# A list schedule computed from the traced instructions and pinned as a fixed order on every engine

A Trainium2 kernel in Tile, reviewed for correctness before it was run.

## The reference

~~~python
import math
import jax, jax.numpy as jnp
from jax import lax
import numpy as np
D_MODEL = 1024
BATCH = 1
SEQ = 256
DEPTH = 2
ATT_HEADS = 8
ATT_KV_HEADS = 2
HEAD_DIM = 64
IDX_HEADS = 8
IDX_DIM = 64
TOPK_MAX = 256
Q_BLOCK = 128
ROPE_THETA = 10000.0
RWKV_HEADS = 4
RWKV_HEAD = 64
RWKV_DECAY_LORA = 32
RWKV_A_LORA = 32
RWKV_MV_LORA = 32
RWKV_GATE_LORA = 64
RWKV_GN_EPS = 64e-5
GDN_HEADS = 4
GDN_HEAD = 64
GDN_CONV = 4
GDN_CHUNK = 64
D_FF = 2816
NORM_EPS = 1e-6
ATT_W = ATT_HEADS * HEAD_DIM
KV_W = ATT_KV_HEADS * HEAD_DIM
RWKV_W = RWKV_HEADS * RWKV_HEAD
GDN_W = GDN_HEADS * GDN_HEAD
MIX_W = ATT_W + RWKV_W + GDN_W
ATT_SPLITS = (ATT_W, KV_W, KV_W, IDX_HEADS * IDX_DIM, IDX_DIM, IDX_HEADS)
RWKV_SPLITS = (RWKV_W, RWKV_W, RWKV_W, RWKV_DECAY_LORA, RWKV_A_LORA, RWKV_GATE_LORA)
GDN_SPLITS = (GDN_W, GDN_W, GDN_W, GDN_W, GDN_HEADS, GDN_HEADS)
RWKV_IN = sum(RWKV_SPLITS)
GROUP_SPLITS = (sum(ATT_SPLITS), RWKV_IN, sum(GDN_SPLITS))
IN_W = sum(GROUP_SPLITS)
kernel_name = 'hybrid_dsa_rwkv7_gdn_macaron'
def split_cols(p, sizes):
    offs = [int(o) for o in np.cumsum(sizes)[:-1]]
    return jnp.split(p, offs, axis=-1)
def rms_norm(x, g, eps=NORM_EPS):
    xf = x.astype(jnp.float32)
    y = xf * lax.rsqrt(jnp.mean(xf * xf, axis=-1, keepdims=True) + eps)
    return (y * g.astype(jnp.float32)).astype(x.dtype)
def l2_normalize(x, eps):
    xf = x.astype(jnp.float32)
    return xf * lax.rsqrt(jnp.sum(xf * xf, axis=-1, keepdims=True) + eps)
def rope(x, pos):
    half = x.shape[-1] // 2
    inv = ROPE_THETA ** (-jnp.arange(half, dtype=jnp.float32) / half)
    ang = pos.astype(jnp.float32)[:, None] * inv[None, :]
    cos, sin = jnp.cos(ang)[:, None, :], jnp.sin(ang)[:, None, :]
    xf = x.astype(jnp.float32)
    x1, x2 = xf[..., :half], xf[..., half:]
    return jnp.concatenate([x1 * cos - x2 * sin, x2 * cos + x1 * sin], axis=-1).astype(x.dtype)
def swiglu(h, w_gate, w_up, w_down):
    return (jax.nn.silu(h @ w_gate) * (h @ w_up)) @ w_down
def dsa_attention(pa, q_norm, k_norm):
    B, L, _ = pa.shape
    q, k, v, qi, ki, wi = split_cols(pa, ATT_SPLITS)
    pos = jnp.arange(L)
    q = rope(rms_norm(q.reshape(B, L, ATT_HEADS, HEAD_DIM), q_norm), pos)
    k = rope(rms_norm(k.reshape(B, L, ATT_KV_HEADS, HEAD_DIM), k_norm), pos)
    v = v.reshape(B, L, ATT_KV_HEADS, HEAD_DIM)
    qi = rope(qi.reshape(B, L, IDX_HEADS, IDX_DIM), pos).astype(jnp.float32)
    ki = rope(ki[:, :, None, :], pos)[:, :, 0].astype(jnp.float32)
    wi = wi.astype(jnp.float32) * (IDX_HEADS ** -0.5 * IDX_DIM ** -0.5)
    n_sel = min(TOPK_MAX, L // 4)
    n_blk = L // Q_BLOCK
    rep = ATT_HEADS // ATT_KV_HEADS
    scale = HEAD_DIM ** -0.5
    def to_blocks(a):
        return a.reshape(B, n_blk, Q_BLOCK, *a.shape[2:]).swapaxes(0, 1)
    def block(args):
        qb, qib, wib, tb = args
        logits = jnp.einsum('bqhd,bsd->bqhs', qib, ki)
        score = jnp.einsum('bqhs,bqh->bqs', jax.nn.relu(logits), wib)
        score = jnp.where(pos[None, None, :] <= tb[None, :, None], score, -jnp.inf)
        _, idx = lax.top_k(score, n_sel)
        valid = idx <= tb[None, :, None]
        ks = jax.vmap(lambda kb, ib: kb[ib])(k, idx).astype(jnp.float32)
        vs = jax.vmap(lambda vb, ib: vb[ib])(v, idx)
        qg = qb.reshape(B, Q_BLOCK, ATT_KV_HEADS, rep, HEAD_DIM).astype(jnp.float32)
        s = jnp.einsum('bqgrd,bqkgd->bqgrk', qg, ks) * scale
        s = jnp.where(valid[:, :, None, None, :], s, -jnp.inf)
        p = jax.nn.softmax(s, axis=-1).astype(vs.dtype)
        o = jnp.einsum('bqgrk,bqkgd->bqgrd', p, vs)
        return o.reshape(B, Q_BLOCK, ATT_W)
    out = lax.map(block, (to_blocks(q), to_blocks(qi), to_blocks(wi), pos.reshape(n_blk, Q_BLOCK)))
    return out.swapaxes(0, 1).reshape(B, L, ATT_W).astype(pa.dtype)
def rwkv7_scan(r, w, k, v, a, b):
    B, L, H, N = r.shape
    def step(S, inp):
        rt, wt, kt, vt, at, bt = inp
        sa = jnp.einsum('bhij,bhj->bhi', S, at)
        S = S * wt[:, :, None, :] + sa[..., None] * bt[:, :, None, :] + vt[..., None] * kt[:, :, None, :]
        return S, jnp.einsum('bhij,bhj->bhi', S, rt)
    xs = tuple(jnp.moveaxis(t, 1, 0) for t in (r, w, k, v, a, b))
    _, y = lax.scan(step, jnp.zeros((B, H, N, N), jnp.float32), xs)
    return jnp.moveaxis(y, 0, 1)
def rwkv7_time_mix(pb, mu, w0, w_up, a0, a_up, g_up, k_k, k_a, r_k, gn_w, gn_b, v_first, v0, v_down, v_up):
    dt = pb.dtype
    B, L, _ = pb.shape
    hb = pb.astype(jnp.float32)
    prev = jnp.pad(hb, ((0, 0), (1, 0), (0, 0)))[:, :-1]
    hb = hb + (prev - hb) * mu
    r, k, v, wd, ad, gd = split_cols(hb, RWKV_SPLITS)
    heads = lambda t: t.reshape(B, L, RWKV_HEADS, RWKV_HEAD)
    w_log = -jax.nn.softplus(-(w0 + jnp.tanh(wd) @ w_up)) - 0.5
    decay = jnp.exp(-jnp.exp(w_log))
    a = jax.nn.sigmoid(a0 + ad @ a_up)
    g = jax.nn.sigmoid(gd) @ g_up
    kk = l2_normalize(heads(k * k_k), 1e-12)
    k = k * (1.0 + (a - 1.0) * k_a)
    if v_first is None:
        v_first = v
    else:
        v = v + (v_first - v) * jax.nn.sigmoid(v0 + (v @ v_down) @ v_up)
    rh, kh, vh = heads(r), heads(k), heads(v)
    y = rwkv7_scan(rh, heads(decay), kh, vh, -kk, kk * heads(a))
    mean = jnp.mean(y, axis=-1, keepdims=True)
    var = jnp.mean(jnp.square(y - mean), axis=-1, keepdims=True)
    y = ((y - mean) * lax.rsqrt(var + RWKV_GN_EPS)).reshape(B, L, RWKV_W) * gn_w + gn_b
    bonus = jnp.sum(rh * kh * r_k, axis=-1, keepdims=True) * vh
    y = (y + bonus.reshape(B, L, RWKV_W)) * g
    return y.astype(dt), v_first
def causal_dwconv(x, w):
    C = x.shape[-1]
    return lax.conv_general_dilated(x, w[:, None, :], window_strides=(1,), padding=[(w.shape[0] - 1, 0)],
                                    dimension_numbers=('NWC', 'WIO', 'NWC'), feature_group_count=C)
def chunk_gated_delta_rule(q, k, v, g, beta):
    B, L, H, Dk = q.shape
    Dv = v.shape[-1]
    C = GDN_CHUNK
    n = L // C
    chunks = lambda t: t.reshape(B, n, C, H, t.shape[-1]).transpose(0, 3, 1, 2, 4)
    q, k, v = chunks(q), chunks(k), chunks(v)
    beta = beta.reshape(B, n, C, H).transpose(0, 3, 1, 2)
    g = jnp.cumsum(g.reshape(B, n, C, H).transpose(0, 3, 1, 2), axis=-1)
    incl = jnp.tril(jnp.ones((C, C), bool))
    strict = jnp.tril(jnp.ones((C, C), bool), -1)
    decay = jnp.exp(jnp.where(incl, g[..., :, None] - g[..., None, :], -jnp.inf))
    kb = k * beta[..., None]
    lower = jnp.where(strict, jnp.einsum('bhncd,bhnsd->bhncs', kb, k) * decay, 0.0)
    rhs = jnp.concatenate([v * beta[..., None], kb * jnp.exp(g)[..., None]], axis=-1)
    sol = lax.linalg.triangular_solve(jnp.eye(C, dtype=jnp.float32) + lower, rhs,
                                      left_side=True, lower=True, unit_diagonal=True)
    u, wk = sol[..., :Dv], sol[..., Dv:]
    intra = jnp.where(incl, jnp.einsum('bhncd,bhnsd->bhncs', q, k) * decay, 0.0)
    def step(S, inp):
        qc, kc, uc, wc, gc, ac = inp
        v_new = uc - jnp.einsum('bhck,bhkv->bhcv', wc, S)
        o = jnp.einsum('bhck,bhkv->bhcv', qc * jnp.exp(gc)[..., None], S) + jnp.einsum('bhcs,bhsv->bhcv', ac, v_new)
        g_last = gc[..., -1]
        S = S * jnp.exp(g_last)[..., None, None] + jnp.einsum(
            'bhck,bhcv->bhkv', kc * jnp.exp(g_last[..., None] - gc)[..., None], v_new)
        return S, o
    xs = tuple(jnp.moveaxis(t, 2, 0) for t in (q, k, u, wk, g, intra))
    _, o = lax.scan(step, jnp.zeros((B, H, Dk, Dv), jnp.float32), xs)
    return o.transpose(1, 0, 3, 2, 4).reshape(B, L, H, Dv)
def gated_deltanet(pc, conv_w, a_log, dt_bias, o_norm):
    dt = pc.dtype
    B, L, _ = pc.shape
    q, k, v, z, b_in, a_in = split_cols(pc.astype(jnp.float32), GDN_SPLITS)
    qkv = jax.nn.silu(causal_dwconv(jnp.concatenate([q, k, v], axis=-1), conv_w.astype(jnp.float32)))
    q, k, v = jnp.split(qkv, 3, axis=-1)
    heads = lambda t: t.reshape(B, L, GDN_HEADS, GDN_HEAD)
    q = l2_normalize(heads(q), 1e-6) * (GDN_HEAD ** -0.5)
    k = l2_normalize(heads(k), 1e-6)
    beta = jax.nn.sigmoid(b_in)
    g = -jnp.exp(a_log.astype(jnp.float32)) * jax.nn.softplus(a_in + dt_bias)
    o = chunk_gated_delta_rule(q, k, heads(v), g, beta)
    o = rms_norm(o, o_norm) * jax.nn.silu(heads(z))
    return o.reshape(B, L, GDN_W).astype(dt)
def setup_inputs(seed: int = 0) -> dict:
    key = jax.random.key(seed)
    ks = iter(jax.random.split(key, 40))
    nrm = lambda shape, s: jax.random.normal(next(ks), shape, jnp.float32) * s
    uni = lambda shape, lo, hi: jax.random.uniform(next(ks), shape, jnp.float32, lo, hi)
    D, F = D_MODEL, D_FF
    dt0 = jnp.exp(uni((DEPTH, GDN_HEADS), math.log(1e-3), math.log(1e-1)))
    return {
        'x': nrm((BATCH, SEQ, D), 1.0),
        'ffn_norm': 1.0 + nrm((DEPTH, 2, D), 0.02),
        'ffn_w_gate': nrm((DEPTH, 2, D, F), D ** -0.5),
        'ffn_w_up': nrm((DEPTH, 2, D, F), D ** -0.5),
        'ffn_w_down': nrm((DEPTH, 2, F, D), F ** -0.5),
        'mix_norm': 1.0 + nrm((DEPTH, D), 0.02),
        'w_in': nrm((DEPTH, D, IN_W), D ** -0.5),
        'w_out': nrm((DEPTH, MIX_W, D), MIX_W ** -0.5),
        'att_q_norm': 1.0 + nrm((DEPTH, HEAD_DIM), 0.02),
        'att_k_norm': 1.0 + nrm((DEPTH, HEAD_DIM), 0.02),
        'rwkv_mu': uni((DEPTH, RWKV_IN), 0.0, 1.0),
        'rwkv_w0': uni((DEPTH, RWKV_W), -6.5, -1.5),
        'rwkv_w_up': nrm((DEPTH, RWKV_DECAY_LORA, RWKV_W), RWKV_DECAY_LORA ** -0.5),
        'rwkv_a0': nrm((DEPTH, RWKV_W), 0.1),
        'rwkv_a_up': nrm((DEPTH, RWKV_A_LORA, RWKV_W), RWKV_A_LORA ** -0.5),
        'rwkv_g_up': nrm((DEPTH, RWKV_GATE_LORA, RWKV_W), RWKV_GATE_LORA ** -0.5),
        'rwkv_k_k': 0.85 + nrm((DEPTH, RWKV_W), 0.05),
        'rwkv_k_a': 1.0 + nrm((DEPTH, RWKV_W), 0.05),
        'rwkv_r_k': nrm((DEPTH, RWKV_HEADS, RWKV_HEAD), 0.1),
        'rwkv_gn_w': 1.0 + nrm((DEPTH, RWKV_W), 0.02),
        'rwkv_gn_b': nrm((DEPTH, RWKV_W), 0.02),
        'rwkv_v0': 1.0 + nrm((DEPTH - 1, RWKV_W), 0.05),
        'rwkv_v_down': nrm((DEPTH - 1, RWKV_W, RWKV_MV_LORA), RWKV_W ** -0.5),
        'rwkv_v_up': nrm((DEPTH - 1, RWKV_MV_LORA, RWKV_W), 0.1 * RWKV_MV_LORA ** -0.5),
        'gdn_conv': nrm((DEPTH, GDN_CONV, 3 * GDN_W), GDN_CONV ** -0.5),
        'gdn_a_log': jnp.log(uni((DEPTH, GDN_HEADS), 1.0, 16.0)),
        'gdn_dt_bias': dt0 + jnp.log(-jnp.expm1(-dt0)),
        'gdn_o_norm': 1.0 + nrm((DEPTH, GDN_HEAD), 0.02),
    }
def reference(x, ffn_norm, ffn_w_gate, ffn_w_up, ffn_w_down, mix_norm, w_in, w_out, att_q_norm, att_k_norm,
              rwkv_mu, rwkv_w0, rwkv_w_up, rwkv_a0, rwkv_a_up, rwkv_g_up, rwkv_k_k, rwkv_k_a, rwkv_r_k,
              rwkv_gn_w, rwkv_gn_b, rwkv_v0, rwkv_v_down, rwkv_v_up, gdn_conv, gdn_a_log, gdn_dt_bias, gdn_o_norm):
    v_first = None
    for l in range(DEPTH):
        x = x + 0.5 * swiglu(rms_norm(x, ffn_norm[l, 0]), ffn_w_gate[l, 0], ffn_w_up[l, 0], ffn_w_down[l, 0])
        p = rms_norm(x, mix_norm[l]) @ w_in[l]
        pa, pb, pc = split_cols(p, GROUP_SPLITS)
        ya = dsa_attention(pa, att_q_norm[l], att_k_norm[l])
        if l == 0:
            vres = (None, None, None)
        else:
            vres = (rwkv_v0[l - 1], rwkv_v_down[l - 1], rwkv_v_up[l - 1])
        yb, v_first = rwkv7_time_mix(pb, rwkv_mu[l], rwkv_w0[l], rwkv_w_up[l], rwkv_a0[l], rwkv_a_up[l],
                                     rwkv_g_up[l], rwkv_k_k[l], rwkv_k_a[l], rwkv_r_k[l], rwkv_gn_w[l],
                                     rwkv_gn_b[l], v_first, *vres)
        yc = gated_deltanet(pc, gdn_conv[l], gdn_a_log[l], gdn_dt_bias[l], gdn_o_norm[l])
        x = x + jnp.concatenate([ya, yb, yc], axis=-1) @ w_out[l]
        x = x + 0.5 * swiglu(rms_norm(x, ffn_norm[l, 1]), ffn_w_gate[l, 1], ffn_w_up[l, 1], ffn_w_down[l, 1])
    return x
_drawn_inputs = setup_inputs
def setup_inputs(seed=0):
    import zlib
    import numpy as np
    out = dict(_drawn_inputs(seed))
    spreads = {}
    factors = {'att_q_norm': 6.303,
     'att_k_norm': 7.567,
     'rwkv_w_up': 2.9,
     'rwkv_a0': 3.465,
     'rwkv_k_k': 3.302,
     'rwkv_gn_w': 5.702,
     'rwkv_gn_b': 5.58,
     'rwkv_v0': 200.0,
     'rwkv_v_down': 64.0,
     'rwkv_v_up': 64.0,
     'gdn_o_norm': 4.662}
    for name, (base, spread) in spreads.items():
        noise = np.random.default_rng([zlib.crc32(name.encode()), seed]).standard_normal(out[name].shape)
        drawn = base * np.exp(spread * noise) if base else spread * noise
        out[name] = __import__('jax').numpy.asarray(drawn.astype(out[name].dtype))
    for name, factor in factors.items():
        out[name] = (out[name] * factor).astype(out[name].dtype)
    return out
~~~

## The kernel before

This version passed the check below.

Parts that the change does not touch are left out, as marked.

~~~python
import math
from contextlib import ExitStack
from types import SimpleNamespace
import numpy as np
import concourse.bass as bass
import concourse.tile as tile
from concourse import mybir
F32 = mybir.dt.float32
F32R = mybir.dt.float32r
AF = mybir.ActivationFunctionType
OP = mybir.AluOpType
AX = mybir.AxisListType
L = 256
D = 1024
FF = 2816
UNIT = 1040
SKEW = 4
WO = ["67521430", "67521430"]
N_1040 = 20
N_520 = 20
N_260 = 0
N_130 = 0
# ... lines 23 to 25 left out
BR = 3
BH = 7
BMM = 0
BTP = 0
ORDER = ["aGaaaarrrGaHrGrHrHrrbbsbbbnbIJitijecijjieejejedicjdieiZjihijZijijihjijhuKuZyKujKuZMLhvwMvvLLfNwfzfNxfx",
         "aGraaaarrrGaHrGrHHrrbbsbbbnbIJitijecijjieejejedijiedjicZiZhijijijihjijhuKuZyKujKuZMLhvwMvvLLfNwfzfNxfx"]
S4 = 1040
NEG = -1.0e30
SEL = -3.0e38
_C = {}
# ... lines 36 to 41 left out
NC_CONST = _n
_P = {}
# ... lines 44 to 49 left out
NC_PAR = _n
def make_consts():
    c = np.zeros((128, NC_CONST), np.float32)
    def put(name, a):
        o, w = _C[name]
        c[:, o:o + w] = np.asarray(a, np.float32).reshape(128, w)
    i = np.arange(128)
    r = i[:, None] % 32
    j = np.arange(32)[None, :]
    put("ident", np.eye(128))
    put("si", r == j)
    put("m1t", -1.0 * ((r // 2 == j // 2) & (r < j)))
# ... lines 62 to 65 left out
    put("gt", s > t)
    put("mkb", np.concatenate([1.0 * (s < t), -1.0 * (s <= t)], 1))
    put("mkk", np.concatenate([1.0 * (s < t), 1.0 * (s <= t)], 1))
    put("hm", (s // 64) == (t // 64))
    put("cb", np.concatenate([np.zeros((128, 128)), np.where(t <= s, 0.0, NEG)], 1))
    half = 32
    inv = np.float32(10000.0) ** (-np.arange(half, dtype=np.float32) / np.float32(half))
    ang = np.arange(L, dtype=np.float32)[:, None] * inv[None, :].astype(np.float32)
    cos, sin = np.cos(ang), np.sin(ang)
    cos = np.concatenate([cos, cos], 1)
    sin = np.concatenate([-sin, sin], 1)
    put("cos", cos.reshape(2, 128, 64).transpose(1, 0, 2))
    put("sin", sin.reshape(2, 128, 64).transpose(1, 0, 2))
    put("hsel", (i[:, None] // 64) == np.arange(2)[None, :])
    put("pwr", np.broadcast_to([-0.5] * 4 + [0.5] * 4, (128, 8)))
    return c
def _cls(n):
# ... lines 83 to 85 left out
def _bufs(n):
    return globals()[f"N_{_cls(n)}"] or None
class K:
    def __init__(self, ctx, tc, I, out):
        self.tc, self.nc, self.I, self.out = tc, tc.nc, I, out
        nc = tc.nc
        self.V, self.A, self.G, self.T = nc.vector, nc.scalar, nc.gpsimd, nc.tensor
        pool = lambda n: ctx.enter_context(tc.tile_pool(name=n))
        self.cp = pool("cp")
# ... lines 95 to 97 left out
        self.ps = ctx.enter_context(tc.tile_pool(name="ps", space=bass.MemoryType.PSUM))
        per = self.cp.tile([128, 2 * D + NC_CONST + 2 * L + 256], F32, name="per")
# ... lines 100 to 107 left out
        nc.scalar.dma_start(self.cn[:, :136], I["consts"][:, :136])
        self.load = lambda t: nc.sync.dma_start(self.x[t], I["x"][t * 128:(t + 1) * 128, :])
        self.load(0)
        self.ident = self.c("ident")
# ... lines 112 to 117 left out
    def mm(self, name="mm"):
        return self.ps.tile([128, 512], F32, tag=name, name=name, bufs=globals().get("B" + name.upper()) or None)
    def tp(self, name="tp"):
        return self.ps.tile([128, 512], F32, tag=name, name=name, bufs=globals().get("B" + name.upper()) or None)
    def s4(self, shape, name, dt=F32):
        n = math.prod(shape)
        assert n <= S4
        t = self.mp.tile([128, _cls(n)], dt, tag=f"c{_cls(n)}", name=name, bufs=_bufs(n))[:, :n]
        if len(shape) == 1:
            return t
        names = "abcd"[:len(shape)]
        return t.rearrange(f"p ({' '.join(names)}) -> p {' '.join(names)}", **dict(zip(names, shape)))
    def sm(self, shape, name, bufs=2):
        n = math.prod(shape)
        t = self.mp.tile([128, _cls(n)], F32, tag=f"c{_cls(n)}", name=name, bufs=_bufs(n))[:, :n]
        if len(shape) == 1:
            return t
        names = "abcd"[:len(shape)]
        return t.rearrange(f"p ({' '.join(names)}) -> p {' '.join(names)}", **dict(zip(names, shape)))
    def unit(self, parts, nk, cols):
        raw = self.wp.tile([128, UNIT], F32, tag="raw", name="raw", bufs=BR)
        rv = raw[:, :nk * cols].rearrange("p (k c) -> p k c", k=nk)
        o = 0
        for ap in parts:
            w = ap.shape[1]
            self.nc.sync.dma_start(rv[:, :, o:o + w], ap.rearrange("(k p) c -> p k c", p=128))
            o += w
        hi = self.wp.tile([128, UNIT], F32R, tag="hi", name="hi", bufs=BH)
        lo = self.wp.tile([128, UNIT], F32R, tag="lo", name="lo", bufs=BH)
        n = nk * cols
        self.A.copy(hi[:, :n], raw[:, :n])
        self.V.tensor_tensor(lo[:, :n], raw[:, :n], hi[:, :n].bitcast(F32), op=OP.subtract)
        return (hi[:, :n].rearrange("p (k c) -> p k c", k=nk), lo[:, :n].rearrange("p (k c) -> p k c", k=nk))
    def units(self, parts, K, per):
        cols = sum(p.shape[1] for p in parts)
        res = []
        for k0 in range(0, K, per):
            k1 = min(K, k0 + per)
            h, l = self.unit([p[k0 * 128:k1 * 128, :] for p in parts], k1 - k0, cols)
            for k in range(k0, k1):
                res.append((h[:, k - k0, :], l[:, k - k0, :]))
        return res
    def mm3(self, ps, x, w, first, last):
        T = self.T
        T.matmul(ps, lhsT=x[0], rhs=w[0], start=first, stop=False)
        T.matmul(ps, lhsT=x[0], rhs=w[1], start=False, stop=False)
        T.matmul(ps, lhsT=x[1], rhs=w[0], start=False, stop=last)
    def split(self, hi, lo, src):
        self.A.copy(hi, src)
        self.V.tensor_tensor(lo, src, hi.bitcast(F32), op=OP.subtract)
    def norm_prep(self, g):
        gb = self.s4([D], "gb")
        self.nc.sync.dma_start(gb, bass.AP(tensor=g.tensor, offset=g.offset, ap=[[0, 128], [1, D]]))
        xh = self.xp.tile([128, 8, L], F32R, name="xh", tag="xh")
        xl = self.xp.tile([128, 8, L], F32R, name="xl", tag="xl")
        return gb, xh, xl
    def norm(self, t, prep, defer):
        gb, xh, xl = prep
        V, A, G, T = self.V, self.A, self.G, self.T
# ... lines 177 to 185 left out
        V.scalar_tensor_tensor(ss[:, 2:3], ss[:, 1:2], 1.0 / D, ss[:, 2:3], op0=OP.mult, op1=OP.add)
        G.tensor_tensor(ss[:, 3:4], ss[:, 2:3], self.c("pwr")[:, 0:1], op=OP.pow)
        for n in range(2):
            if not defer:
                V.scalar_tensor_tensor(xn[:, half[n]], xt[:, half[n]], ss[:, 3:4], gb[:, half[n]], op0=OP.mult, op1=OP.mult)
            tp = self.tp()
# ... lines 192 to 196 left out
    def down(self, lhs, w_ap, order, scale, late):
        KC = len(order)
        acc = [[self.mm() for n in range(2)] for t in range(2)]
        us = []
        def go(k, t, n):
            h, l = us[k]
            sl = slice(n * 512, (n + 1) * 512)
            self.mm3(acc[t][n], lhs(order[k], t), (h[:, sl], l[:, sl]), k == 0, k == KC - 1)
        for k in range(KC):
            us += self.units([w_ap[order[k] * 128:(order[k] + 1) * 128, :]], 1, 1)
            if k < KC - SKEW:
                for t in range(2):
# ... lines 209 to 218 left out
    def spread(self, rs):
        V, T = self.V, self.T
# ... lines 221 to 228 left out
    def ffn(self, l, f):
        I, V, A, T = self.I, self.V, self.A, self.T
# ... lines 231 to 235 left out
        ug = self.units([wg[:512, 0:512]], 4, 2)
        if l == 0 and f == 0:
            self.load(1)
        rs[1] = self.norm(1, prep, True)
        ug += self.units([wg[512:, 0:512]], 4, 2)
        hh, hl = [], []
        def hold():
            hh.append(self.s4([4, L], "hth", F32R))
            hl.append(self.s4([4, L], "htl", F32R))
            return hh[-1], hl[-1]
        h0, l0 = hold()
        acc = {}
        for i, us in enumerate((ug, None)):
            us = us or self.units([wu[:, 0:512]], 8, 2)
            for t in range(2):
                ps = acc[i, t] = self.mm()
                for k in range(8):
                    self.mm3(ps, (xh[:, k, t * 128:(t + 1) * 128], xl[:, k, t * 128:(t + 1) * 128]), us[k], k == 0, k == 7)
# ... lines 254 to 267 left out
        for c0 in range(512, FF, 512):
            cw = min(512, FF - c0)
            nb = cw // 128
            ht, lt = hold()
            acc = []
            for i, w in enumerate((wg, wu)):
                us = self.units([w[:, c0:c0 + cw]], 8, 1024 // cw)
                pp = [self.mm() for _ in range(nb // 2)]
                acc.append(pp)
                for k in range(8):
                    for b in range(nb):
                        o = pp[b // 2][:, (b % 2) * L:(b % 2 + 1) * L]
                        h, lo = [p[:, b * 128:(b + 1) * 128] for p in us[k]]
                        mm = lambda a, c, s: T.matmul(o, lhsT=a, rhs=c[:, k, :], start=s and k == 0 and b % 2 == 0,
                                                      stop=k == 7, skip_group_check=True)
                        mm(h, xh, True)
                        mm(h, xl, False)
                        mm(lo, xh, False)
                if i == 0:
                    for late in lates:
# ... lines 288 to 290 left out
                g = [self.sm([512], "gu"[i] + "r") for _ in pp]
                for q, ps in enumerate(pp):
                    two = lambda ap: ap.rearrange("p (b t) -> p b t", b=2)
                    V.tensor_tensor(two(g[q]), two(ps), rb[:, None, :].to_broadcast([128, 2, L]), op=OP.mult)
                    if i == 0:
                        A.activation(g[q], g[q], AF.Silu)
                        sg.append(g[q])
                    else:
                        V.tensor_tensor(g[q], g[q], sg[q], op=OP.mult)
                        self.split(ht[:, 2 * q:2 * q + 2, :], lt[:, 2 * q:2 * q + 2, :], two(g[q]))
        def lhs(k, t):
            c, b = divmod(k, 4)
            ts = slice(t * 128, (t + 1) * 128)
            return hh[c][:, b, ts], hl[c][:, b, ts]
        self.down(lhs, wd, range(FF // 128), 0.5, lambda: None)
    def proj_f(self, w, c0, n, xn, sink):
        _, xh, xl = xn
        T = self.T
        us = self.units([w[:, c0:c0 + n]], 8, 1024 // n)
        self.second()
        ps = self.mm()
        for b in range(n // 128):
            o = ps[:, b * L:(b + 1) * L]
            for k in range(8):
                h, l = us[k][0][:, b * 128:(b + 1) * 128], us[k][1][:, b * 128:(b + 1) * 128]
                T.matmul(o, lhsT=h, rhs=xh[:, k, :], start=k == 0, stop=False)
                T.matmul(o, lhsT=h, rhs=xl[:, k, :], start=False, stop=False)
                T.matmul(o, lhsT=l, rhs=xh[:, k, :], start=False, stop=k == 7)
        sink(ps[:, :n * 2].rearrange("p (b t) -> p b t", t=L))
    def second(self):
        if not self.second_done:
            self.second_done = True
            self.norm(1, self.xn, False)
    def proj_t(self, parts, xn, sink):
        _, xh, xl = xn
        cols = sum(p.shape[1] for p in parts)
        us = self.units(parts, 8, UNIT // cols)
        for t in range(2):
            ts = slice(t * 128, (t + 1) * 128)
            if t:
                self.second()
            ps = self.mm()[:, :cols]
            for k in range(8):
                self.mm3(ps, (xh[:, k, ts], xl[:, k, ts]), us[k], k == 0, k == 7)
            yield
            yield from sink(t, ps)
    def inverse(self, lts, res):
        V, A, G, T = self.V, self.A, self.G, self.T
        bdt = self.s4([8, 128], "bdt")
        G.memset(bdt, 0.0)
        res += [bdt[:, 0:4], bdt[:, 4:8]]
        bc = lambda m: self.c(m)[:, None, :].to_broadcast([128, 8, 32])
        flat = lambda ap: ap.rearrange("p h c -> p (h c)")
        blk = [slice(q * 32, (q + 1) * 32) for q in range(4)]
        lt = lambda h: lts[h // 4][:, h % 4, :]
        D = self.sm([8, 32], "D")
        for r in blk:
            for i, e in enumerate(lts):
                A.copy(D[r, 4 * i:4 * i + 4], e[r, :, r])
        S, ST = self.sm([8, 32], "S"), self.sm([8, 32], "ST")
# ... lines 351 to 354 left out
        for b in (2, 4, 8, 16):
# ... lines 356 to 361 left out
            X = self.sm([8, 32], "X")
# ... lines 363 to 369 left out
            S, ST = self.sm([8, 32], "S"), self.sm([8, 32], "ST")
# ... lines 371 to 376 left out
        X = self.sm([8, 32], "X")
# ... lines 378 to 400 left out
        X = self.sm([8, 64], "X64")
# ... lines 402 to 410 left out
    def solve(self, inv, R, name):
# ... lines 412 to 414 left out
        W = self.sm([4, 64], name + "W")
# ... lines 416 to 425 left out
    def rwkv(self, l, w, xn):
        V, A, G, T = self.V, self.A, self.G, self.T
        P = lambda n: self.p(l, n)
        X = SimpleNamespace(mb=[None, None], mk=[None, None], vt=[None, None], ps=[None, None], gw=[None, None])
        def pre():
# ... lines 431 to 437 left out
            for q in (1, 0):
                n = 4 - q
                G.memset(pb[q][:, :, 0:1], 0.0)
                for j in range(0, n, 2):
                    c = min(2, n - j)
                    self.proj_f(w, 1352 + (q * 4 + j) * 128, c * 128, xn,
                                lambda ps: A.copy(pb[q][:, j:j + c, 1:], ps))
                    for i in range(j, j + c):
                        m = q * 4 + i
# ... lines 447 to 449 left out
                    yield
            r, k, v, lo = hb[0][:, 0:2, :], hb[0][:, 2:4, :], hb[1][:, 0:2, :], hb[1][:, 2, :]
            lup = P("lup")
            lt = self.sm([L], "lt", 1)
            A.activation(lt[0:32], lo[0:32], AF.Tanh)
            A.activation(lt[64:128], lo[64:128], AF.Tanh, scale=0.5)
            V.tensor_scalar(lt[64:128], lt[64:128], 0.5, 0.5, op0=OP.mult, op1=OP.add)
            def lora(lhs, rhs, out, bias):
                ps = self.tp()
                for b in range(2):
                    T.matmul(ps[:, b * L:(b + 1) * L], lhsT=lhs(b), rhs=rhs, start=True, stop=True)
                for b in range(2):
                    A.activation(out[:, b, :], ps[:, b * L:(b + 1) * L], AF.Tanh, bias=hp[:, bias + b:bias + b + 1], scale=0.5)
            e1 = self.s4([2, 2, L], "wa")
            lw, a = e1[:, 0], e1[:, 1]
            lora(lambda b: lup[0:32, b * 128:(b + 1) * 128], lt[0:32, :], lw, 0)
            lora(lambda b: lup[32:64, b * 128:(b + 1) * 128], lo[32:64, :], a, 2)
            sc = -0.5 * math.exp(-0.5)
            V.tensor_scalar(lw, lw, sc, sc, op0=OP.mult, op1=OP.add)
            V.tensor_scalar(a, a, 0.5, 0.5, op0=OP.mult, op1=OP.add)
            yield
            if l == 0:
                vf = self.vfirst
                G.tensor_copy(vf, v)
            else:
                ps = self.tp()
                for b in range(2):
# ... lines 477 to 480 left out
                sg, dv = t2[:, 0], t2[:, 1]
                lora(lambda b: P("vup")[0:32, b * 128:(b + 1) * 128], vd[0:32, :], sg, 4)
                V.tensor_scalar(sg, sg, 0.5, 0.5, op0=OP.mult, op1=OP.add)
                V.tensor_tensor(dv, self.vfirst, v, op=OP.subtract)
# ... lines 485 to 520 left out
            yield
            v4 = lambda ap: ap.rearrange("p b (t c) -> p b t c", t=2)
            e4 = [e.rearrange("p (b t) c -> p b t c", b=2) for e in ee]
            ar = self.s4([2, 2, 2, 128], "ar")
# ... lines 525 to 553 left out
        def out(t, i, terms):
            ps = self.tp()
            for b in range(2):
                if t:
                    T.matmul(ps[:, b * 128:(b + 1) * 128], lhsT=X.ar[:, b, t, i, :], rhs=X.zb[:, b, :], start=True, stop=False,
                             skip_group_check=True)
                for h in (2 * b, 2 * b + 1):
                    c = slice(h * 64, (h + 1) * 64)
                    for n, (m, x) in enumerate(terms):
                        T.matmul(ps[:, c], lhsT=m[:, h, i * 128:(i + 1) * 128], rhs=x[:, c], start=not t and n == 0,
                                 stop=n + 1 == len(terms), skip_group_check=True)
            return ps
        def chain(t):
# ... lines 567 to 578 left out
            R = self.sm([4, 64], "rR")
            A.copy(R.rearrange("p h c -> p (h c)"), ps[:, 0:256])
            yield
            W = self.solve(self.inv[t][0], R, "r")
            Wf = W.rearrange("p h c -> p (h c)")
            yield
            if t == 0:
                ps = self.tp()
                for b in range(2):
                    c = slice(b * 128, (b + 1) * 128)
                    T.matmul(ps[:, c], lhsT=kbt[:, 1, c], rhs=vv[:, c], start=True, stop=False)
                    T.matmul(ps[:, c], lhsT=kbt[:, 0, c], rhs=Wf[:, c], start=False, stop=True)
                X.zb = self.sm([2, 128], "rzb", 1)
                for b in range(2):
# ... lines 593 to 596 left out
        def fin(t):
# ... lines 598 to 605 left out
            V.tensor_scalar(mv[:, :, 1:2], mv[:, :, 1:2], 64e-5, None, op0=OP.add)
            G.tensor_tensor(mv[:, :, 1], mv[:, :, 1], self.c("pwr")[:, 0:4], op=OP.pow)
            for h in range(4):
                V.tensor_scalar(y[:, h, :], ps[:, h * 64:(h + 1) * 64], mv[:, h, 0:1], mv[:, h, 1:2], op0=OP.subtract, op1=OP.mult)
# ... lines 610 to 615 left out
        def gate(t):
# ... lines 617 to 621 left out
            A.copy(g, ps[:, 0:256])
            h4 = lambda ap: ap.rearrange("p (h c) -> p h c", h=4)
            G.tensor_tensor(gw[:, 0], g, P("gnw"), op=OP.mult)
            G.tensor_tensor(h4(gw[:, 1]), h4(X.vt[t]), X.rb[:, 8 + t * 4:12 + t * 4][:, :, None].to_broadcast([128, 4, 64]), op=OP.mult)
# ... lines 626 to 631 left out
    def gdn(self, l, w, xn):
        V, A, G, T = self.V, self.A, self.G, self.T
        P = lambda n: self.p(l, n)
        X = SimpleNamespace(mg=[None, None], W=[None, None])
        def proj():
# ... lines 637 to 640 left out
            for q, dst in ((0, qk), (1, vv)):
                n = 4 - 2 * q
                G.memset(pg[q][:, :, 0:3], 0.0)
                for j0 in range(0, n, 2):
                    self.proj_f(w, 2248 + (q * 4 + j0) * 128, 256, xn, lambda ps: A.copy(pg[q][:, j0:j0 + 2, 3:], ps))
                    for j in (j0, j0 + 1):
                        s = lambda i: cw[:, (q * 4 + j) * 4 + i:(q * 4 + j) * 4 + i + 1]
                        A.activation(dst[:, j, :], pg[q][:, j, 3:], AF.Copy, scale=s(3))
                        for i in range(3):
# ... lines 650 to 655 left out
        def gates():
            ba = self.ba
            sp = self.sm([8, 8], "sp", 1)
            be, xx, ab, u, s1, s2, pl, gg = [sp[:, i].rearrange("p (t h) -> p t h", t=2) for i in range(8)]
            bc = lambda ap: ap[:, None, :].to_broadcast([128, 2, 4])
            A.activation(be, ba[:, :, 0:4], AF.Tanh, scale=0.5)
            V.tensor_scalar(be, be, 0.5, 0.5, op0=OP.mult, op1=OP.add)
# ... lines 663 to 673 left out
            V.tensor_scalar(pl, pl, 2.0, None, op0=OP.mult)
            V.scalar_tensor_tensor(gg, xx, 0.0, pl, op0=OP.max, op1=OP.add)
            ea = self.sm([4], "ea")
            A.activation(ea, P("alog"), AF.Exp)
# ... lines 678 to 690 left out
            for t in range(2):
# ... lines 692 to 697 left out
                G.tensor_tensor(d1, d1, self.c("incl")[:, None, :].to_broadcast([128, 4, 128]), op=OP.mult)
                X.dd.append(d1)
                yield
        def norms():
# ... lines 702 to 711 left out
            V.tensor_scalar(sse.rearrange("p t h -> p (t h)"), ps[:, 0:16], 1e-6, None, op0=OP.add)
            G.tensor_tensor(pw, sse, self.c("pwr")[:, None, :].to_broadcast([128, 2, 8]), op=OP.pow)
            V.reciprocal(rc[:, :, 4:8], sse[:, :, 4:8])
            X.pw = pw
# ... lines 716 to 724 left out
        def tile(t):
# ... lines 726 to 738 left out
            for h in range(4):
                b, i = divmod(h, 2)
                V.scalar_tensor_tensor(m[:, h], pp[i][:, b * 256:(b + 1) * 256].rearrange("p (q c) -> p q c", q=2),
                                       X.cs[:, t, h:h + 1], X.dd[t][:, h, :][:, None, :].to_broadcast([128, 2, 128]),
# ... lines 743 to 757 left out
        def chain(t):
            qk = X.qk
            ts = slice(t * 128, (t + 1) * 128)
            R = X.vt[:, t]
# ... lines 762 to 770 left out
            else:
# ... lines 772 to 776 left out
                R = self.sm([4, 64], "gR", 1)
# ... lines 778 to 784 left out
            W = X.W[t] = self.solve(self.inv[t][1], R, "g")
# ... lines 786 to 796 left out
        def fin(t):
            W = X.W[t]
# ... lines 799 to 802 left out
            if t:
                V.tensor_tensor(u, X.qz, ps, op=OP.add)
            else:
                A.copy(u, ps)
            s2 = self.sm([4, 64], "gs2")
# ... lines 808 to 812 left out
            V.tensor_scalar(ss, ss, 1e-6, None, op0=OP.add)
            G.tensor_tensor(ss, ss, self.c("pwr")[:, 0:4], op=OP.pow)
            V.tensor_tensor(ss, ss, X.qs[:, 0, t], op=OP.mult)
            V.tensor_tensor(u, u, ss[:, :, None].to_broadcast([128, 4, 64]), op=OP.mult)
# ... lines 817 to 821 left out
    def att(self, l, w, xn):
        V, A, G, T = self.V, self.A, self.G, self.T
        P = lambda n: self.p(l, n)
        X = SimpleNamespace(sb=[None, None])
        rt = self.sm([4, 2, 64], "rt", 1)
        cos = self.c("cos").rearrange("p (t c) -> p t c", t=2)
        sin = self.c("sin").rearrange("p (t c) -> p t c", t=2)
        for i, (a, b) in enumerate((("cos", "qn"), ("sin", "qns"), ("cos", "kn"), ("sin", "kns"))):
            G.tensor_tensor(rt[:, i], self.c(a).rearrange("p (t c) -> p t c", t=2),
                            P(b)[:, None, :].to_broadcast([128, 2, 64]), op=OP.mult)
        def rope(dst, src, c, s, n, tmp):
            bc = lambda ap, w: ap[:, None, :].to_broadcast([128, n, w]) if len(src.shape) == 3 else \
                ap[:, None, None, :].to_broadcast([128, src.shape[1], src.shape[2], w])
            i = (slice(None),) * (len(src.shape) - 1)
            lo, hi = i + (slice(0, 32),), i + (slice(32, 64),)
            G.tensor_tensor(tmp[lo], src[hi], bc(s[:, 0:32], 32), op=OP.mult)
            G.tensor_tensor(tmp[hi], src[lo], bc(s[:, 32:64], 32), op=OP.mult)
            V.tensor_tensor(dst, src, bc(c, 64), op=OP.mult)
            V.tensor_tensor(dst, dst, tmp, op=OP.add)
# ... lines 841 to 844 left out
        def sink_kv(t, ps):
# ... lines 846 to 852 left out
            V.tensor_scalar(ss[:, 0], ss[:, 0], 1.0 / 64, 1e-6, op0=OP.mult, op1=OP.add)
            G.tensor_tensor(ss[:, 1], ss[:, 0], self.c("pwr")[:, 0:2], op=OP.pow)
            kr = self.sm([4, 64], "kr")
            rope(kr[:, 0:2], kk, rt[:, 2, t], rt[:, 3, t], 2, tm)
# ... lines 857 to 884 left out
        def index(t):
            nk = 128 * (t + 1)
            cb = self.c("cb")[:, 256 - nk:256]
            wk = self.sm([2, 256], f"wk{t}", 1)
            acc, bias = wk[:, 0, 0:nk], wk[:, 1, 0:nk]
            for jj in range(2):
                pp = [self.tp(), self.tp()]
# ... lines 892 to 895 left out
                                 start=True, stop=True)
                for i in range(2):
                    rl = self.sm([2, 256], "rl")
                    A.activation(rl[:, :, 0:nk], pp[i].rearrange("p (j c) -> p j c", j=2)[:, :, 0:nk], AF.Relu)
                    for j in range(2):
                        h = 4 * jj + 2 * j + i
                        V.scalar_tensor_tensor(acc, rl[:, j, 0:nk], wi[:, t, h:h + 1], cb if h == 0 else acc,
                                               op0=OP.mult, op1=OP.add)
            yield
            m8 = self.sm([8], "m8")
            for i in range(8):
                V.max(m8, acc)
                V.match_replace(acc, m8, acc, SEL)
            V.tensor_scalar(bias, acc, -2.0e38, NEG, op0=OP.is_gt, op1=OP.mult)
            V.tensor_tensor(bias, bias, cb, op=OP.add)
            X.sb[t] = bias
            yield
        qT, qs = [None, None], [None, None]
        def sink_q(t, ps):
            q, tm, qr = self.sm([8, 64], "q"), self.sm([8, 64], "tm"), self.sm([8, 64], "qr")
            A.copy(q, ps.rearrange("p (h c) -> p h c", h=8))
            ss = self.sm([2, 8], "qss")
            A.activation(tm, q, AF.Square)
            V.tensor_reduce(ss[:, 0], tm, axis=AX.X, op=OP.add)
            V.tensor_scalar(ss[:, 0], ss[:, 0], 64e-6, None, op0=OP.add)
            qs[t] = ss[:, 1]
            G.tensor_tensor(qs[t].rearrange("p (r g) -> p g r", g=2), ss[:, 0].rearrange("p (g r) -> p g r", g=2),
                            self.c("pwr")[:, 0:4][:, None, :].to_broadcast([128, 2, 4]), op=OP.pow)
            gr = lambda ap: ap.rearrange("p (g r) c -> p g r c", g=2)
            rg = qr.rearrange("p (r g) c -> p g r c", g=2)
            rope(rg, gr(q), rt[:, 0, t], rt[:, 1, t], 8, gr(tm))
            yield
            tp = self.tp()
            for j in range(4):
                T.transpose(tp[:, j * 128:(j + 1) * 128], qr[:, 2 * j:2 * j + 2].rearrange("p h c -> p (h c)"), self.ident)
            qT[t] = self.sm([4, 128], f"qT{t}")
            A.copy(qT[t], tp.rearrange("p (j c) -> p j c", j=4))
            yield
        def proj_q():
            yield from self.proj_t([w[:, 0:512]], xn, sink_q)
        def soft(t):
            nk = 128 * (t + 1)
            hs = 8 // (t + 1)
            s = [self.s4([hs, nk], f"s{t}") for _ in range(t + 1)]
            pT = [self.s4([hs, t + 1, 128], f"pT{t}") for _ in range(t + 1)]
            st = self.sm([4, 8], "ast")
            mx, nm, sm, ri = [st[:, i] for i in range(4)]
            for rr in range(2):
                pp = [self.tp(), self.tp()]
                for r in range(2):
                    for g in range(2):
                        pr = slice(g * 64, g * 64 + 64)
                        T.matmul(pp[g][:, r * 256:r * 256 + nk], lhsT=qT[t][pr, 2 * rr + r, :], rhs=kT[pr, 0, 0:nk],
                                 start=True, stop=True)
                for r in range(2):
                    for g in range(2):
                        i = 4 * rr + 2 * r + g
                        V.tensor_tensor_reduce(out=s[i // hs][:, i % hs, :], in0=pp[g][:, r * 256:r * 256 + nk], in1=X.sb[t],
                                               scale=1.0, scalar=-3.0e38, op0=OP.add, op1=OP.max, accum_out=mx[:, i:i + 1])
                n4 = slice(4 * rr, 4 * rr + 4)
                V.scalar_tensor_tensor(nm[:, n4], mx[:, n4], -1.0, qs[t][:, n4], op0=OP.mult, op1=OP.mult)
                for i in range(4 * rr, 4 * rr + 4):
                    se = s[i // hs][:, i % hs, :]
                    A.activation(se, se, AF.Exp, bias=nm[:, i:i + 1], scale=qs[t][:, i:i + 1], accum_out=sm[:, i:i + 1])
                yield
            V.reciprocal(ri, sm)
            po = self.tp("po")
            for q in range(2):
                for c in range(t + 1):
                    tp = self.tp()
                    for i in range(4):
                        T.transpose(tp[:, i * 128:(i + 1) * 128], s[(q * 4 + i) // hs][:, (q * 4 + i) % hs, c * 128:(c + 1) * 128], self.ident)
                    A.copy(pT[q * 4 // hs][:, (q * 4) % hs:(q * 4) % hs + 4, c, :], tp.rearrange("p (i c) -> p i c", i=4))
                for i in range(4):
                    h = q * 4 + i
                    g = h % 2
                    for c in range(t + 1):
                        T.matmul(po[:, h * 64:(h + 1) * 64], lhsT=pT[h // hs][:, h % hs, c, :], rhs=kv[c][:, 128 + g * 64:192 + g * 64],
                                 start=c == 0, stop=c == t)
            o = self.sm([8, 64], f"o{t}")
            V.tensor_tensor(o.rearrange("p (g r) c -> p r g c", g=2), po.rearrange("p (r g c) -> p r g c", r=4, g=2),
                            ri.rearrange("p (r g) -> p r g", g=2)[:, :, :, None].to_broadcast([128, 4, 2, 64]), op=OP.mult)
            yield
            self.y_out(t, o.rearrange("p h c -> p (h c)"), 0, 4)
            yield
        return {"a": (proj_kv(), ""), "b": (proj_qi(), ""), "c": (index(0), "ab"), "d": (index(1), "ab"), "e": (proj_q(), "a"),
                "f": (soft(0), "ec"), "h": (soft(1), "ed")}
    def mixers(self, l):
        I = self.I
        self.pp[l] = self.cp.tile([128, NC_PAR], F32, name="pp", tag="pp")
        self.nc.sync.dma_start(self.pp[l], I["params"][l])
        xn = self.xn = self.norm_prep(I["mix_norm"][l])
        self.norm(0, xn, False)
        self.second_done = False
        w = I["w_in"][l]
        self.yo = [(self.s4([4, L], f"yh{i}", F32R), self.s4([4, L], f"yl{i}", F32R)) for i in range(2)]
        self.low, self.inv = [[None, None], [None, None]], [[], []]
        threads = {**self.rwkv(l, w, xn), **self.gdn(l, w, xn), **self.att(l, w, xn),
                   "i": (self.inverse(self.low[0], self.inv[0]), "sI"), "j": (self.inverse(self.low[1], self.inv[1]), "tJ")}
        done = set()
        self.trace = self.trace + [""]
        def step(c):
            if c in done:
                return False
            for q in threads[c][1]:
                if q not in done and step(q):
                    return True
            for _ in threads[c][0]:
                self.trace[l] += c
                return True
            done.add(c)
            return False
        for c in ORDER[l]:
            step(c)
        for c in threads:
            while step(c):
                pass
        def lhs(k, t):
            h, lo = self.yo[k // 4]
            ts = slice(t * 128, (t + 1) * 128)
            return h[:, k % 4, ts], lo[:, k % 4, ts]
        self.down(lhs, I["w_out"][l], [int(c) for c in WO[l]], 1.0, lambda: None)
    def setup_mix(self):
        self.G.memset(self.zero, 0.0)
        self.nc.sync.dma_start(self.cn[:, 136:], self.I["consts"][:, 136:])
_BIG = ["ffn_norm", "ffn_w_gate", "ffn_w_up", "ffn_w_down", "mix_norm", "w_in", "w_out"]
def body(k):
    for l in range(2):
        k.ffn(l, 0)
        if l == 0:
            k.setup_mix()
        k.mixers(l)
        k.ffn(l, 1)
    for t in range(2):
        for n in range(2):
            k.nc.sync.dma_start(k.out[t * 128:(t + 1) * 128, n * 512:(n + 1) * 512], k.x[t][:, n * 512:(n + 1) * 512])
def build(tc, I, out):
    with ExitStack() as ctx:
        body(K(ctx, tc, I, out))
def pack(inp):
    p = np.zeros((2, 128, NC_PAR), np.float32)
    def put(l, name, a, rows=slice(0, 128)):
        o, w = _P[name]
        p[l, rows, o:o + w] = a
    for l in range(2):
        feat = lambda a: np.asarray(a).reshape(-1, 128).T
        put(l, "mu", feat(inp["rwkv_mu"][l]))
        put(l, "w0", feat(inp["rwkv_w0"][l]))
        put(l, "a0", feat(inp["rwkv_a0"][l]))
        put(l, "kk", feat(inp["rwkv_k_k"][l]))
        put(l, "ka", feat(inp["rwkv_k_a"][l]))
        put(l, "rk", feat(inp["rwkv_r_k"][l]))
        put(l, "conv", np.asarray(inp["gdn_conv"][l]).reshape(4, 6, 128).transpose(2, 1, 0).reshape(128, 24))
        q, k = np.asarray(inp["att_q_norm"][l]), np.asarray(inp["att_k_norm"][l])
        put(l, "qn", q[None])
        put(l, "qns", np.concatenate([q[32:], q[:32]])[None])
        put(l, "kn", k[None])
        put(l, "kns", np.concatenate([k[32:], k[:32]])[None])
        put(l, "gnw", inp["rwkv_gn_w"][l][None])
        put(l, "gnb", inp["rwkv_gn_b"][l][None])
        put(l, "on", inp["gdn_o_norm"][l][None])
        put(l, "dtb", inp["gdn_dt_bias"][l][None])
        put(l, "alog", inp["gdn_a_log"][l][None])
        put(l, "lup", inp["rwkv_w_up"][l], slice(0, 32))
        put(l, "lup", inp["rwkv_a_up"][l], slice(32, 64))
        put(l, "lup", inp["rwkv_g_up"][l], slice(64, 128))
        if l:
            put(l, "v0", feat(inp["rwkv_v0"][l - 1]))
            put(l, "vdn", np.asarray(inp["rwkv_v_down"][l - 1]).reshape(2, 128, 32).transpose(1, 0, 2).reshape(128, 64))
            put(l, "vup", inp["rwkv_v_up"][l - 1], slice(0, 32))
    return p
def kernel(**inputs):
    import concourse.bacc as bacc
    from concourse.bass_utils import run_bass_kernel_spmd
    inp = {k: np.asarray(v) for k, v in inputs.items()}
    arrays = {"x": inp["x"].reshape(L, D), "consts": make_consts(), "params": pack(inp)}
    for n in _BIG:
        arrays[n] = inp[n]
    arrays = {k: np.ascontiguousarray(v) for k, v in arrays.items()}
    nc = bacc.Bacc("TRN2", target_bir_lowering=False, num_devices=1)
    aps = {k: nc.dram_tensor(f"in_{k}", v.shape, mybir.dt.from_np(v.dtype), kind="ExternalInput").ap() for k, v in arrays.items()}
    out = nc.dram_tensor("out", (L, D), F32, kind="ExternalOutput").ap()
    with tile.TileContext(nc, auto_bufs=True) as tc:
        build(tc, aps, out)
    r = run_bass_kernel_spmd(nc, [{f"in_{k}": v for k, v in arrays.items()}], core_ids=[0])
    return r.results[0]["out"].reshape(1, L, D)
~~~

## The change

After the whole kernel is traced, `Plan` rebuilds the dependency graph from the access patterns, gives each instruction an estimated cost, and ranks it by the length of its remaining critical path. A greedy simulation of the five engines, the DMA stream, the eight PSUM banks and the three weight-ring tags then yields an order per engine. `pin` hands that order to the tile scheduler as NoSync edges between neighbours, so the build follows the planned order instead of the scheduler's own heap. The arithmetic of the kernel is untouched and only the issue order should change.

~~~diff
--- before.py
+++ after.py
@@ -1017,8 +1017,163 @@
         self.down(lhs, I["w_out"][l], [int(c) for c in WO[l]], 1.0, lambda: None)
     def setup_mix(self):
         self.G.memset(self.zero, 0.0)
         self.nc.sync.dma_start(self.cn[:, 136:], self.I["consts"][:, 136:])
+PE, ACT, DVE, POOL, SP = [getattr(mybir.EngineType, n) for n in ("PE", "Activation", "DVE", "Pool", "SP")]
+HOP = {PE: 200.0, ACT: 190.0, DVE: 60.0, POOL: 80.0, SP: 0.0}
+def _mask(ap):
+    b = ap.bass_ap
+    dims = [tuple(d) for d in b.ap]
+    w = math.prod(b.tensor.shape[1:])
+    p0, f0 = divmod(b.offset, w)
+    p0 += b.tensor.base_partition or 0
+    pm = ((1 << dims[0][1]) - 1) << p0
+    f = np.array([f0])
+    for s, n in dims[1:]:
+        f = (f[:, None] + np.arange(n) * s).ravel()
+    bits = np.zeros(int(f.max()) // 8 * 8 + 8, np.uint8)
+    bits[f] = 1
+    return pm, int.from_bytes(np.packbits(bits, bitorder="little").tobytes(), "little")
+def _cols(ap):
+    return math.prod(n for _, n in list(ap.ap)[1:])
+class Plan:
+    def __init__(self, nc, tc, caps, bias):
+        self.nc, self.tc, self.caps, self.bias = nc, tc, caps, bias
+        self.ins = [i for i in nc.cur_bb.bb.instructions if i.engine in HOP and i.is_tile_traced and any(hasattr(a, "bass_ap") for a in i.outs)]
+        self.graph()
+    def cost(self, i):
+        kind, e = type(i).__name__, i.engine
+        aps = [a for a in list(i.outs) + list(i.ins) if hasattr(a, "bass_ap")]
+        n = max(_cols(a) for a in aps)
+        if kind == "InstDMACopy":
+            return 50.0
+        if e == PE:
+            m = i.ins[0]
+            n = _cols(m)
+            if m.dtype == F32R:
+                return n * 0.4545
+            if i.is_transpose:
+                return n * 0.84
+            k = list(m.ap)[0][1]
+            return {32: 35.0, 64: max(107.0, n * 1.0)}.get(k, max(205.0, n * 1.67))
+        if e == ACT:
+            return 80.0 + n * 0.85 + 60.0 * (len(aps) > 2) + 70.0 * (len(aps) > 4)
+        if e == POOL:
+            if kind == "InstMemset":
+                return 90.0 + n * 0.83
+            return 350.0 + n * 165.0 if getattr(i, "op", None) == OP.pow else 130.0 + n * 2.3
+        fast = kind == "InstTensorScalarPtr" and len(aps) == 2
+        slow = kind == "InstTensorScalarPtr" and len(aps) == 4
+        if kind == "InstTensorTensorScan" or n == 129:
+            return 600.0
+        return 80.0 + n * (0.52 if fast else 1.05) + 60.0 * slow
+    def graph(self):
+        hist, masks = {}, {}
+        self.n = {i.name: k for k, i in enumerate(self.ins)}
+        N = len(self.ins)
+        self.pred = [set() for _ in range(N)]
+        self.use = [[] for _ in range(N)]
+        self.left = {}
+        self.eng = [i.engine for i in self.ins]
+        self.dur = [self.cost(i) for i in self.ins]
+        self.bytes = [0] * N
+        for k, i in enumerate(self.ins):
+            seen = set()
+            if type(i).__name__ == "InstDMACopy":
+                self.bytes[k] = 128 * 4 * max(_cols(a) for a in i.outs)
+            for wr, aps in ((False, i.ins), (True, i.outs)):
+                for a in aps:
+                    if not hasattr(a, "bass_ap") or "DRam" in type(a.bass_ap.tensor).__name__:
+                        continue
+                    t = a.bass_ap.tensor.name
+                    key = (t, a.bass_ap.offset, str(a.bass_ap.ap))
+                    if key not in masks:
+                        masks[key] = _mask(a)
+                    pm, fm = masks[key]
+                    h = hist.setdefault(t, [])
+                    for (k2, w2, p2, f2) in h:
+                        if (wr or w2) and k2 != k and p2 & pm and f2 & fm:
+                            self.pred[k].add(k2)
+                    h.append((k, wr, pm, fm))
+                    if wr:
+                        hist[t] = [e for e in h if e[0] == k or e[2] & ~pm or e[3] & ~fm] if len(h) > 8 else h
+                    tag = self.tag(t)
+                    if tag and t not in seen:
+                        seen.add(t)
+                        self.use[k].append(t)
+                        self.left[t] = self.left.get(t, 0) + 1
+        self.succ = [[] for _ in range(N)]
+        for k in range(N):
+            for p in self.pred[k]:
+                self.succ[p].append(k)
+        self.tail = [0.0] * N
+        for k in reversed(range(N)):
+            e, m = self.eng[k], 0.0
+            for s in self.succ[k]:
+                hop = 2000.0 + self.bytes[k] / 180.0 if self.bytes[k] else 0.0 if self.eng[s] == e else HOP[e]
+                m = max(m, self.tail[s] + hop)
+            self.tail[k] = m + self.dur[k]
+    def tag(self, t):
+        g = t.rsplit("_", 1)[0]
+        g = "ps" if g in ("mm", "tp", "po") else g
+        return g if g in self.caps else None
+    def run(self, prio):
+        N = len(self.ins)
+        free = dict.fromkeys(HOP, 0.0)
+        ready = {e: [] for e in HOP}
+        order = {e: [] for e in HOP}
+        deg = [len(p) for p in self.pred]
+        at = [0.0] * N
+        slots = {g: [0.0] * c for g, c in self.caps.items()}
+        held, left, dma = set(), dict(self.left), 0.0
+        for k in range(N):
+            if not deg[k]:
+                ready[self.eng[k]].append(k)
+        for _ in range(N):
+            best = None
+            for e in HOP:
+                for k in ready[e]:
+                    t = max(free[e], at[k])
+                    for u in self.use[k]:
+                        if u not in held:
+                            s = slots[self.tag(u)]
+                            t = max(t, min(s)) if s else math.inf
+                    c = (t, -prio[k], k)
+                    if t < math.inf and (best is None or c[0] < best[0] or (c < best and self.eng[best[2]] == e)):
+                        best = c
+            if best is None:
+                return math.inf, None
+            t, _, k = best
+            e = self.eng[k]
+            ready[e].remove(k)
+            order[e].append(k)
+            for u in self.use[k]:
+                if u not in held:
+                    held.add(u)
+                    s = slots[self.tag(u)]
+                    s.remove(min(s))
+            free[e] = end = t + self.dur[k]
+            if self.bytes[k]:
+                dma = max(dma, t + 600.0) + self.bytes[k] / 290.0
+                end = max(dma, t + 2000.0)
+            for u in self.use[k]:
+                left[u] -= 1
+                if not left[u]:
+                    slots[self.tag(u)].append(end + HOP[e])
+            for s in self.succ[k]:
+                at[s] = max(at[s], end + (HOP[e] if self.eng[s] != e else 0.0))
+                deg[s] -= 1
+                if not deg[s]:
+                    ready[self.eng[s]].append(s)
+        return max(free.values()), order
+    def pin(self):
+        t, order = self.run([x + self.bias(i) for x, i in zip(self.tail, self.ins)])
+        assert order, "the order is stuck"
+        after = mybir.DependencyInfo(mybir.DependencyClass.NoSync, mybir.DependencyReason.DATA)
+        for l in order.values():
+            for a, b in zip(l, l[1:]):
+                self.tc.add_manual_dep(self.ins[b], self.ins[a].name, after, reason="order")
+        return t
 _BIG = ["ffn_norm", "ffn_w_gate", "ffn_w_up", "ffn_w_down", "mix_norm", "w_in", "w_out"]
 def body(k):
     for l in range(2):
         k.ffn(l, 0)
@@ -1031,8 +1186,9 @@
             k.nc.sync.dma_start(k.out[t * 128:(t + 1) * 128, n * 512:(n + 1) * 512], k.x[t][:, n * 512:(n + 1) * 512])
 def build(tc, I, out):
     with ExitStack() as ctx:
         body(K(ctx, tc, I, out))
+        Plan(tc.nc, tc, {"ps": 8, "raw": BR, "hi": BH, "lo": BH}, lambda i: 0.0).pin()
 def pack(inp):
     p = np.zeros((2, 128, NC_PAR), np.float32)
     def put(l, name, a, rows=slice(0, 128)):
         o, w = _P[name]
~~~

## The check

The check is the build for the chip, then a run in the instruction-level simulator with its race detector on. The run must end, and the outputs must be finite and agree with the reference within bounds. The ways it can end:

A. it passes
B. a data race: two accesses to the same memory (SBUF, PSUM or DRAM) that nothing orders, a PSUM bank conflict among them
C. a semaphore race: a wait that different increments can meet, or an increment or clear that is not ordered with a wait and can change what the wait sees
D. deadlock or hang: instructions wait on each other for ever, whether the build finds the cycle, the simulator stops, or the run times out
E. NaN or inf turns up in an output or on the way
F. wrong values: finite, but they differ from the reference by more than the check allows
G. a read of memory that was never written or still holds another tile's data, or an access out of bounds
H. the build refuses the kernel: no space, an operand or instruction that the hardware rules do not allow, or a check of the builder such as low-precision accumulation
I. the chip stops the program with an error

## The review, before the run

No instruction changes, so shapes, dtypes, initialisation and per-element arithmetic stay as in the version that passed. The question is whether the pinned orders agree with the constraints the tile scheduler already holds. Each `add_manual_dep(self.ins[b], self.ins[a].name, after, ...)` is a hard edge. If a pinned edge contradicts an existing one, the combined graph has a cycle.

**Same-bank order in PSUM (high risk).** `graph` adds an edge only if `p2 & pm and f2 & fm`, so it goes by exact columns. The framework keeps same-bank accesses within one tensor in program order.
- In `proj_f`, `o = ps[:, b * L:(b + 1) * L]` puts b=0 in columns 0–255 and b=1 in columns 256–511 of one bank.
- `Plan` sees two independent chains of 24 matmuls. Each matmul costs 256·0.4545 ≈ 116 ns, and both chains end in the same `A.copy`, so their tails are equal.
- After b=0's first matmul, b=0's second has a tail 116 ns shorter than b=1's first. `c = (t, -prio[k], k)` therefore picks b=1.
- The pinned PE order is b0, b1, b0, b1, while the code finishes b0 first. Under bank-level ordering this is a direct cycle.
- Without that ordering the numbers on a chip would be wrong. Each half has `start=k == 0`. The Trainium skill, "PSUM — Partial Sum Buffer", says such a start clears the written bits of the whole bank in the quadrants written. b0's next matmul would then overwrite its partial sum.
- `out(t)` with t=0 has the same pattern over 64-column heads.

**First-write order within a tag (high risk).** Tiles of one tag get their slots in the code's first-write order. `run` gives a slot to whichever ready instruction wins, and `pred` has no edge between successive tiles of a tag.
- Weight DMAs have no data predecessors, so SP order is purely by tail.
- In `ffn` chunk 0 the code loads four `wg` units and then four `wu` units.
- Each unit covers two k steps, and each k step is three matmuls of 512·0.4545 ≈ 233 ns, so the tail falls about 1.4 µs per unit.
- The first `wu` unit should trail the first `wg` unit by little more than the Silu step, about 0.5–1.3 µs by the cost formula. It is therefore pinned ahead of the third `wg` unit (2.8 µs behind).
- SP then demands `wu` before `wg`, while the `raw` tag demands the reverse. The `hi` and `lo` tags are exposed in the same way.
- The down projection repeats this. Its k=0 weights carry a chain of 22·3·233 ≈ 15.4 µs. That beats late gate chunks, so down weights and `mm` accumulators are pinned before earlier-coded tiles.

**Unmodelled slots.** `caps` holds only `ps`, `raw`, `hi` and `lo`. The `c1040` and `c520` tags have 20 slots each, and the smaller classes are sized automatically. `run` treats all of them as unlimited, so even a dependency-valid order can hold too many scratch tiles at once. The planner's own greedy PSUM allocation can also stop at `assert order, "the order is stuck"`.

**Checked and found safe.**
- Edge direction: b is the dependent and a its predecessor, which matches the API.
- `_mask`: partition and column decoding handles offsets and zero strides for 4-byte tiles.
- History pruning drops only entries covered by the new write.
- FFN chunk pairs with `b % 2 == 0`, only as far as the cleared bits go: equal tails tie-break by index, so the clearing matmul still comes first.
- Races and semaphores: the framework still generates every wait, and NoSync edges remove none.
- NaN and uninitialised reads: true data dependencies stay enforced.

The least trustworthy place is `pin` over orders from a graph that lacks both the per-tag allocation order and the same-bank order. The build should find instructions waiting on each other. On a chip, wrong values is the alternative if same-bank matmuls may really be swapped.

Chances: A 6%, B 2%, C 1%, D 73%, E 1%, F 10%, G 2%, H 4%, I 1%.

Forecast: D.

## The result

The version deadlocked.

~~~text
DeadlockException: cap-gate deadlock; caps={per_cp_56: 1, c1040_mp_65: 20, xh_xp_59: 1, xl_xp_59: 1, c16_mp_65: 9, tp_ps_68: 2, raw_wp_62: 3, hi_wp_62: 7, lo_wp_62: 7, mm_ps_68: 4, c130_mp_65: 1, c260_mp_65: 10, c520_mp_65: 20, pp_cp_56: 1, c32_mp_65: 1, c65_mp_65: 2, po_ps_68: 1}: Deadlock detected!
  line 1234, in kernel: with tile.TileContext(nc, auto_bufs=True) as tc:
~~~

## Why

**What the message fixes.** The exception is raised at `with tile.TileContext(nc, auto_bufs=True) as tc:`. `pin` had therefore returned and `assert order, "the order is stuck"` had not fired. The plan was complete under its own rules, and the build could not place it under the real slot counts. The message prints those counts but names no waiting instruction.

**A circle that the code forces.** The cap list holds `pp_cp_56: 1`. `Plan` receives only `{"ps": 8, "raw": BR, "hi": BH, "lo": BH}`, so `pp` has no limit in the plan.

1. Inputs in DRAM are skipped in `graph`. If each tile has its own tensor name, as `t.rsplit("_", 1)` presumes, both `self.nc.sync.dma_start(self.pp[l], I["params"][l])` and every weight load have no predecessor. All are ready on SP at time 0.
2. `run` compares `(t, -prio[k], k)`, so start time comes before priority.
3. At most three weight units fit `BR = 3`. After that, `t = max(t, min(s)) if s else math.inf` puts every further weight load at infinity.
4. A raw slot comes back only after its two readers. They cannot start before the load's planned end, `end = max(dma, t + 2000.0)`.
5. SP issues cost 50 ns each. The loads without a modelled cap therefore go out in the first few hundred nanoseconds, the layer-1 `pp` load among them.
6. `pin` fixes that order with the layer-1 `pp` load ahead of the fourth weight load.

In code order come the weights of `ffn(0, 0)`, then the `pp` tile of `mixers(0)`, then the `pp` tile of `mixers(1)`. The last one waits for the only slot, which the tile of `mixers(0)` takes first. Some of that tile's readers, such as the `lora` matmuls that read `lup`, need all of `ffn(0, 0)`, and the slot comes back only after every reader. Its weights are 8 units for the first chunk, 32 for the next four, 4 for the last and 22 down, 66 in all. All but at most three are pinned on SP behind the waiting load.

**The same gap elsewhere.**
- `gb` is a `c1040` tile and is also uncapped, so the `gb` loads of later stages overtake too. In code they follow `hth` and `htl` tiles of the same tag, whose first writes still need weights. Tiles of one tag are first written in code order, and `graph` holds no such edge.
- `g = "ps" if g in ("mm", "tp", "po") else g` pools eight banks. The build has `mm_ps_68: 4`, `tp_ps_68: 2` and `po_ps_68: 1`.
- A down chain is 22 · 698 ns ≈ 15.4 µs. The gate chains of the chunks at 1536, 2048 and 2560 come to roughly 13 µs or less. The plan can therefore open the four down accumulators, all four `mm` slots, before chunks that down itself needs.

**Repair.** None is shown.
- The smallest is to drop the `Plan(...).pin()` line. The scheduling is then that of the version that passed, and the purpose is lost.
- To keep the purpose, `run` must use the build's own tags and counts, with `mm`, `tp` and `po` apart and `pp` and the scratch classes included. `graph` must also chain the first writes of each tag in code order. Adding names to `caps` is not enough for scratch, because `tag` goes by tile name while the pool's tag is `c{_cls(n)}`. Counts set automatically would have to be fixed by hand first. The same-bank order of the groups in `proj_f` would have to be kept as well. Not run.

**Nothing to do with it.** The kernel arithmetic is unchanged, and the edge direction in `add_manual_dep` is right.

**Not settled.** The message does not say which circle the scheduler met first. It also does not show whether the same-bank interleaving of `proj_f` would have been refused, or would have given wrong values once the slots were right.

## On a chip

Nothing reaches a chip, because the build stops before there is a program. If a repaired plan really interleaved the two halves in `proj_f`, the Trainium skill, "PSUM — Partial Sum Buffer", says the second `start` would clear the first half's written bits, and the chip would give wrong sums without an error. No run shows whether the build would let that order through.

## The review in hindsight

The forecast was right. What decided it was setting the pinned edges against the slot rules the scheduler already holds: `pred` "has no edge between successive tiles of a tag", and `run` treats the other tags "as unlimited".

One step was wrong: "Weight DMAs have no data predecessors, so SP order is purely by tail." The tuple in `run` starts with the time `t`, and an exhausted `raw` list gives infinity. Loads without a modelled cap therefore overtake the blocked weight loads whatever their tails. Following SP through its first picks would have put the layer-1 `pp` load and the later `gb` loads ahead of the fourth weight load. That step needs no estimate of Silu or matmul cost. The single `pp` slot is printed only in the message, but the first-write order of `gb` after `hth` and `htl` in one tag could be read beforehand.

The review also passed over the pooling in `tag`, although `mm` and `tp` visibly allocate under separate tags. It put same-bank order first, while the message speaks of a cap gate. Its down-projection bullet does point at a possible conflict with the four `mm` slots.

## What to carry to other kernels

When a change pins a computed order onto a scheduler that also hands out slots, check that the planner has every tag, the real count of each, and the code's first-write order. In a planner that picks by start time, an uncapped load that is ready runs ahead as soon as the capped ones block, so trace the first picks of the DMA queue by hand. A plan that completes under its own model proves nothing about a build with tighter limits.
